# A change to a kernel

A Trainium2 kernel in raw Bass. Each change is traced through the code before it is run; then its result is given, and at the end why.

## The inputs

From the reference program:

~~~python
D_MODEL = 2048
BATCH = 1
SEQ = 128
DEPTH = 1
DEC_BATCH = 1
DEC_SEQ = 512
PAST_LEN = 128
GRID_W = 64
NA_HEADS = 8
NA_HEAD_DIM = 64
NA_WIDTH = NA_HEADS * NA_HEAD_DIM
NA_WIN_ROWS = 8
NA_WIN_COLS = 16
SG_GROUPS = 4
SG_GROUP_DIM = 128
SG_WIDTH = SG_GROUPS * SG_GROUP_DIM
SG_CHUNK = 128
RW_HEADS = 16
RW_HEAD_DIM = 64
RW_WIDTH = RW_HEADS * RW_HEAD_DIM
DECAY_LORA = 64
AAA_LORA = 64
GATE_LORA = 128
N_EXPERTS = 16
D_EXPERT = 1024
CAPACITY_FACTOR = 2
N_MOD = 6
NORM_EPS = 1e-6
GN_EPS = 64e-5
IN_COLS = 3 * NA_WIDTH + 2 * SG_WIDTH + 3 * RW_WIDTH + DECAY_LORA + AAA_LORA + GATE_LORA
kernel_name = 'hybrid_diffusion_natten_sgu_rwkv7_ec_step'
_drawn_inputs = setup_inputs
def setup_inputs(seed: int = 0) -> dict:
    key = jax.random.key(seed)
    ks = iter(jax.random.split(key, 40))
    L, D = DEPTH, D_MODEL
    def nrm(shape, scale):
        return scale * jax.random.normal(next(ks), shape, jnp.float32)
    return {
        'x_prompt': nrm((BATCH, SEQ, D), 1.0),
        'x_sample': nrm((DEC_BATCH, DEC_SEQ, D), 1.0),
        'cache_k': nrm((DEC_BATCH, L, PAST_LEN, NA_HEADS, NA_HEAD_DIM), 1.0),
        'cache_v': nrm((DEC_BATCH, L, PAST_LEN, NA_HEADS, NA_HEAD_DIM), 1.0),
        'state_wkv': nrm((DEC_BATCH, L, 2, RW_HEADS, RW_HEAD_DIM, RW_HEAD_DIM), 1.0),
        'c': nrm((DEC_BATCH, D), 1.0),
        'c_ctx': nrm((D,), 1.0),
        'w_ada': nrm((L, D, N_MOD * D), 0.5 * D ** -0.5),
        'b_ada': nrm((L, N_MOD * D), 0.02),
        'g_pre_mix': 1.0 + nrm((L, D), 0.02),
        'g_post_mix': 1.0 + nrm((L, D), 0.02),
        'g_pre_ffn': 1.0 + nrm((L, D), 0.02),
        'g_post_ffn': 1.0 + nrm((L, D), 0.02),
        'w_in': nrm((L, D, IN_COLS), D ** -0.5),
        'na_rpb': nrm((L, NA_HEADS, 2 * NA_WIN_ROWS - 1, 2 * NA_WIN_COLS - 1), 0.1),
        'sg_gain': 1.0 + nrm((L, SG_WIDTH), 0.02),
        'sg_w': nrm((L, SG_GROUPS, SG_CHUNK, SG_CHUNK), SG_CHUNK ** -0.5),
        'sg_b': 1.0 + nrm((L, SG_GROUPS, SG_CHUNK), 0.02),
        'rw_w0': jax.random.uniform(next(ks), (L, 2, RW_WIDTH), jnp.float32, -5.0, 0.0),
        'rw_w2': nrm((L, 2, DECAY_LORA, RW_WIDTH), 0.1 * DECAY_LORA ** -0.5),
        'rw_a0': nrm((L, 2, RW_WIDTH), 0.1),
        'rw_a2': nrm((L, 2, AAA_LORA, RW_WIDTH), 0.5 * AAA_LORA ** -0.5),
        'rw_g2': nrm((L, GATE_LORA, RW_WIDTH), GATE_LORA ** -0.5),
        'rw_kk': 0.85 + nrm((L, RW_WIDTH), 0.02),
        'rw_ka': 1.0 + nrm((L, RW_WIDTH), 0.02),
        'rw_rk': nrm((L, RW_HEADS, RW_HEAD_DIM), 0.1),
        'rw_ln_w': 1.0 + nrm((L, RW_WIDTH), 0.02),
        'rw_ln_b': nrm((L, RW_WIDTH), 0.02),
        'w_out': nrm((L, D, D), D ** -0.5),
        'w_router': nrm((L, D, N_EXPERTS), D ** -0.5),
        'w_gate': nrm((L, N_EXPERTS, D, D_EXPERT), D ** -0.5),
        'w_up': nrm((L, N_EXPERTS, D, D_EXPERT), D ** -0.5),
        'w_down': nrm((L, N_EXPERTS, D_EXPERT, D), D_EXPERT ** -0.5),
    }
def setup_inputs(seed=0):
    import zlib
    import numpy as np
    out = dict(_drawn_inputs(seed))
    spreads = {}
    factors = {'g_post_mix': 2.748,
     'g_post_ffn': 8.0,
     'na_rpb': 4.195,
     'sg_gain': 4.995,
     'sg_b': 3.567,
     'rw_w2': 6.546,
     'rw_kk': 3.505,
     'rw_ln_w': 4.347,
     'rw_ln_b': 8.0}
    for name, (base, spread) in spreads.items():
        noise = np.random.default_rng([zlib.crc32(name.encode()), seed]).standard_normal(out[name].shape)
        drawn = base * np.exp(spread * noise) if base else spread * noise
        out[name] = __import__('jax').numpy.asarray(drawn.astype(out[name].dtype))
    for name, factor in factors.items():
        out[name] = (out[name] * factor).astype(out[name].dtype)
    return out
~~~

## The kernel

This version passes the check below. Parts that the changes do not touch are left out, as marked.

~~~python
from contextlib import ExitStack
import numpy as np
import concourse.bass as bass
from concourse import mybir
F32 = mybir.dt.float32
ALU = mybir.AluOpType
ACT = mybir.ActivationFunctionType
AX_X = mybir.AxisListType.X
P = 128
D = 2048
KD = D // P
TP, TS = 128, 512
T = TP + TS
NT = T // P
GRID_W, NAH, DH = 64, 8, 64
# ... lines 16 to 19 left out
CK = 64
NCK = T // CK
NCP = TP // CK
NE, DE = 16, 1024
# ... lines 24 to 29 left out
NR = 2 * (TS // GRID_W) - 1
ZQ, ZK, ZU, ZR, ZKC, ZV, ZX = 0, 4, 8, 12, 20, 28, 36
# ... lines 32 to 34 left out
        self.eng, self.sem, self.n = eng, sem, 0
# ... lines 36 to 39 left out
def dram_ap(ap, offset, dims):
    return bass.AP(tensor=ap.tensor, offset=ap.offset + offset, ap=[list(d) for d in dims])
def bcast_rows(ap, offset, n, rows=P):
    return dram_ap(ap, offset, [[0, rows], [1, n]])
def block_modulation(nc, c, c_ctx, w_ada, b_ada, g_pre, vectors, rpb, x_prompt, x_sample, w_in, ident_d, par_d,
                     ident, cond_t, table, hT, gsc, shift, ring_in, w_got):
    NB, TILES = 8, 4
    GC = NB * 512
    RING = 4
    NV = sum(v_rows for _, v_rows in vectors)
    NR_ALL = NV + 3 * KD
    WB = 256
    X_AFTER = [0, 3, 6, 9, 12]
    X_TURN = [2, 5, 8, 11, 14]
    with ExitStack() as ctx:
        def sb(name, shape):
            return ctx.enter_context(nc.sbuf_tensor(name, shape, F32))
        def sem(name):
            return nc.alloc_semaphore(name)
        cond = sb("ada_cond", [2 * KD, P])
        cond_s = sb("ada_cond_silu", [2 * KD, P])
        cond_w = sb("ada_cond_w", [P, KD, 32])
        ring = sb("ada_ring", [P, RING, GC])
        rows = sb("ada_rows", [P, 2, 512])
# ... lines 64 to 68 left out
        acc = ctx.enter_context(nc.psum_tensor("ada_acc", [P, NB // TILES, 512], F32))
        turn = ctx.enter_context(nc.psum_tensor("ada_turn", [P, 512], F32))
        xps = ctx.enter_context(nc.psum_tensor("ada_xps", [P, 4, 512], F32))
# ... lines 72 to 77 left out
        ss_done, rs_done, turned, h_act, h_dve = (sem("ada_" + n) for n in ("ss", "rs", "xturned", "hact", "hdve"))
# ... lines 79 to 134 left out
        def _(pe):
            pe.wait_ge(silu_done, 1)
            pe.wait_ge(ident_made, 2)
            pe.transpose(turn[:, 0:2 * KD], cond_s[:], ident[0:2 * KD, 0:2 * KD]).then_inc(cond_turned, 1)
            pe.wait_ge(cond_ready, 2)
            pe.wait_ge(vec_in, 16 * (len(vectors) + 2))
            pe.transpose(turn[:, 2 * KD:2 * KD + NR_ALL], vrow[:], ident[0:NR_ALL, 0:NR_ALL]).then_inc(par_turned, 1)
            for k in range(KD):
                pe.wait_ge(w_in_sem[k % RING], 16 * (k // RING + 1))
                for b in range(NB):
                    mm = pe.matmul(acc[32 * (b % TILES):32 * (b % TILES) + 32, b // TILES, :], cond_w[:, k, :],
                                   ring[:, k % RING, b * 512:(b + 1) * 512], start=(k == 0), stop=(k == KD - 1))
                mm.then_inc(k_used, 1)
                if k in X_TURN:
                    t = X_TURN.index(k)
                    pe.wait_ge(rs_done, 3 * t + 3)
                    for q in range(4):
                        if t:
                            pe.wait_ge(h_dve if q % 2 else h_act, 2 * (t - 1) + q // 2 + 1)
                        for j in range(4):
                            kx = 4 * q + j
                            mm = pe.transpose(xps[:, q, j * P:(j + 1) * P], xt[:, t % 2, kx * P:(kx + 1) * P], ident[:])
                        mm.then_inc(turned, 1)
            pe.wait_ge(h_act, 2 * NT)
            pe.wait_ge(h_dve, 2 * NT)
            for part in range(2):
                pe.wait_ge(row_act if part else row_dve, 1)
                for q in range(4):
                    mm = pe.transpose(xps[:, part, q * P:(q + 1) * P], rows[:, part, q * P:(q + 1) * P], ident[:])
                mm.then_inc(mod_turned, 1)
        @block.vector
        def _(dve):
            link = Chain(dve, dchain).link
            dve.wait_ge(cond_turned, 1)
            nc.vector.tensor_copy(cond_t[:].rearrange("p c k -> p (c k)"), turn[:, 0:2 * KD]).then_inc(cond_ready, 1)
# ... lines 170 to 175 left out
            link(nc.vector.scalar_tensor_tensor(gain1[:], par[:, NV + KD:NV + 2 * KD], 1.0, gain, ALU.add, ALU.mult))
            for t in range(NT):
                dve.wait_ge(ss_done, 2 * t + 1)
                nc.vector.tensor_scalar(rstd[:, t:t + 1], ssq[:, t:t + 1], 1.0 / D, NORM_EPS, ALU.mult, ALU.add).then_inc(rs_done, 1)
                dve.wait_ge(ss_done, 2 * t + 2)
                nc.vector.reciprocal(rstd[:, t:t + 1], rr[:, t:t + 1]).then_inc(rs_done, 1)
                dve.wait_ge(rs_done, 3 * t + 2)
                nc.vector.tensor_scalar(xt[:, t % 2, :], xt[:, t % 2, :], rstd[:, t:t + 1], None, ALU.mult).then_inc(rs_done, 1)
                for q in (1, 3):
                    dve.wait_ge(turned, 4 * t + q + 1)
                    nc.vector.tensor_copy(hT[:, 4 * q:4 * q + 4, t * P:(t + 1) * P],
                                          xps[:, q, :].rearrange("p (k n) -> p k n", n=P)).then_inc(h_dve, 1)
            dve.wait_ge(k_used, KD)
            nc.vector.tensor_copy(rows[:, 0, :], acc[:, 0, :]).then_inc(row_dve, 1)
            def by_cond(part):
                return xps[:, part, :].rearrange("p (q j r) -> p r j q", q=4, j=TILES)[:, 0:2]
            def columns(v):
                return v.rearrange("p (j q) -> p j q", q=4).unsqueeze(1).to_broadcast([P, 2, TILES, 4])
            def whole(v):
                return v.rearrange("p c (j q) -> p c j q", q=4)
            dve.wait_ge(mod_turned, 1)
            link(nc.vector.tensor_tensor(whole(shift[:]), by_cond(0), columns(par[:, NV:NV + KD]), ALU.add))
# ... lines 198 to 392 stand in the diff
        def sb(name, shape):
            return ctx.enter_context(nc.sbuf_tensor(name, shape, F32))
        def sem(name):
            return nc.alloc_semaphore(name)
        ident = sb("gk_ident", [P, P])
        vs = sb("gk_vs", [P, NT, SGG, P])
        sq = sb("gk_sq", [P, NT, SGG, P])
        gain = sb("gk_gain", [P, SGG, P])
        ws = sb("gk_ws", [P, SGG, P])
        wst = sb("gk_wst", [P, SGG, P])
        brow = sb("gk_brow", [1, SGG, P])
        ones = sb("gk_ones", [1, P])
        ss, sr, rs = sb("gk_ss", [P, NT * SGG]), sb("gk_sr", [P, NT * SGG]), sb("gk_rs", [P, NT * SGG])
        eps = sb("gk_eps", [P, 2])
        ut = sb("gk_ut", [P, SGG, T])
# ... lines 408 to 411 left out
        k2 = sb("gk_k2", [P, PB, T])
        nrm = sb("gk_nrm", [P, NPAIR, T])
        ps = ctx.enter_context(nc.psum_tensor("gk_ps", [P, 8, 512], F32))
        par_in, k_in = sem("gk_parin"), (sem("gk_kin0"), sem("gk_kin1"))
        small_in, vs_in, ut_in = sem("gk_small"), sem("gk_vsin"), sem("gk_utin")
        made, made_eps = sem("gk_made"), sem("gk_mdeps")
# ... lines 418 to 423 left out
        def _(sp):
            sp.dma_start(par[:], par_d).then_inc(par_in, 16)
            for p in range(0, NPAIR, PB):
                sp.dma_start(kt[:, p:p + PB, :], z_d[ZKC + p:ZKC + p + PB].rearrange("g p t -> p g t")).then_inc(k_in[p // PB], 16)
            sp.dma_start(vs[:].rearrange("p t g c -> p t (g c)"), vs_d.rearrange("t p c -> p t c")).then_inc(vs_in, 16)
            sp.dma_start(ident[:], ident_d).then_inc(small_in, 16)
# ... lines 430 to 432 left out
            sp.dma_start(ut[:], z_d[ZU:ZU + SGG].rearrange("g p t -> p g t")).then_inc(ut_in, 16)
# ... lines 434 to 440 left out
        def _(pool):
            nc.gpsimd.memset(ones[:], 1.0)
            nc.gpsimd.memset(eps[:, 0:1], NORM_EPS)
            nc.gpsimd.memset(eps[:, 1:2], 1e-12).then_inc(made, 1)
        @block.tensor
        def _(pe):
            pe.wait_ge(made, 2)
            def sums(p0):
                for p in range(p0, p0 + PB):
# ... lines 450 to 454 left out
                    pe.matmul(ps[:, b + 1, 0:T - 512], blk[:], k2[:, p % PB, 512:T], start=True, stop=True).then_inc(sumd, 1)
# ... lines 456 to 459 left out
            for g in range(SGG):
                tr = pe.transpose(ps[:, 0, g * P:(g + 1) * P], ws[:, g, :], ident[:])
# ... lines 462 to 464 left out
            for g in range(SGG):
                if g >= 4:
                    pe.wait_ge(gated, 2 * (g - 3))
                for t in range(NT):
                    dst = ps[:, 4 + g, 0:P] if t == 0 else ps[:, g, (t - 1) * P:t * P]
                    pe.matmul(dst, vs[:, t, g, :], wst[:, g, :], start=True, stop=False)
                    mm = pe.matmul(dst, ones[:], brow[:, g, :], start=False, stop=True)
# ... lines 472 to 474 left out
        def _(act):
            act.wait_ge(made, 2)
            def flat(p):
# ... lines 478 to 529 left out
def block_attention(nc, z_d, v_d, cache_k, cache_v, ident_d, bias_d, o_d, new_k, new_v):
    GR = TS // GRID_W
    QS = DH ** -0.5
    NP, NB = NAH // 2, 8
    TILES = [1, 2, 3, 4, 0]
    PAIRS = [(p, t) for p in range(NP) for t in TILES]
    NPAIRS = len(PAIRS)
    HEADS = (slice(0, DH), slice(DH, P))
    BIASED = [(p, t, hh) for p, t in PAIRS for hh in range(2) if t]
    with ExitStack() as ctx:
        def sb(name, shape):
            return ctx.enter_context(nc.sbuf_tensor("at_" + name, shape, F32))
        def sem(name):
            return nc.alloc_semaphore("at_" + name)
        ident, colmask, none = sb("ident", [P, P]), sb("colmask", [P, GRID_W]), sb("none", [P, TP])
# ... lines 545 to 553 left out
        ps_o = ctx.enter_context(nc.psum_tensor("at_ps_o", [P, 2, 512], F32))
        once, made, bias_ready, q_ready, pre_turned, kct_ready = (sem(n) for n in ("once", "made", "biasrdy", "qready", "preturned", "kctr"))
# ... lines 556 to 578 left out
            def load_bias(n):
                p, t, hh = BIASED[n]
                if n >= NB:
                    sp.wait_ge(maxed, unit_of(n - NB) + 1)
                for r2 in range(2):
                    row = (2 * p + hh) * NR + (GR - 1) - 2 * (t - 1) - r2
                    sp.dma_start(bias[r2 * GRID_W:(r2 + 1) * GRID_W, n % NB, 0:TS].rearrange("c (r k) -> c r k", k=GRID_W),
                                 toep[row:row + GR].rearrange("r c k -> c r k")).then_inc(bias_in[n % NB], 16)
# ... lines 587 to 798 left out
    ORDER = [list(range(NCK)), list(range(NCP))[::-1] + list(range(NCP, NCK))[::-1]]
# ... lines 800 to 813 left out
    index = {j: n for n, j in enumerate(plan)}
# ... lines 815 to 827 left out
        def sb(name, shape):
            return ctx.enter_context(nc.sbuf_tensor("rw_" + name, shape, F32))
        def sem(name):
            return nc.alloc_semaphore("rw_" + name)
# ... lines 832 to 858 left out
        once_in, loads, loads_free, made = sem("once"), sem("loads"), sem("loadsfree"), sem("made")
# ... lines 860 to 876 left out
            def load(p):
                for dst, row in ((rt, ZR), (kt, ZKC), (vt, ZV)):
                    sp.dma_start(dst[:], z_d[bass.ds(row + p, 1)].rearrange("o p t -> p (o t)")).then_inc(loads, 16)
                sp.dma_start(kk[:], kk_d[bass.ds(p, 1)].rearrange("o p t -> p (o t)")).then_inc(loads, 16)
                for d in range(2):
                    sp.dma_start(wa2[0:64, d, :], w2[0, d, :, bass.ds(p * P, P)]).then_inc(loads, 16)
                    sp.dma_start(wa2[64:P, d, :], a2[0, d, :, bass.ds(p * P, P)]).then_inc(loads, 16)
                    sp.dma_start(sin[:, d, :], state[d, bass.ds(2 * p, 2)].rearrange("o v k -> (o v) k")).then_inc(loads, 16)
            def store(p):
                for d in range(2):
                    sp.wait_ge(w_ev, (2 * p + d) * NCK + NCP + 1)
                    sp.dma_start(state_out[d, bass.ds(2 * p, 2)].rearrange("o v k -> (o v) k"), fo[:, d, :]).then_inc(fo_out, 16)
                sp.wait_ge(osum_done, p + 2)
                sp.dma_start(o_raw_d[bass.ds(p, 1)].rearrange("o p t -> p (o t)"), osum[:]).then_inc(o_out, 16)
# ... lines 891 to 1256 left out
    slabs, slot = KD - res, n % len(ring_in)
# ... lines 1258 to 1263 left out
        def sb(name, shape):
            return ctx.enter_context(nc.sbuf_tensor("ro_" + name, shape, F32))
        def sem(name):
            return nc.alloc_semaphore("ro_" + name)
# ... lines 1268 to 1271 left out
        ps = [ctx.enter_context(nc.psum_tensor(f"ro_{n}", [P, 1024], F32)) for n in ("mean", "var", "bonus", "gate")]
        once, made, sx_done, ch = sem("once"), sem("made"), sem("sx"), sem("ch")
        loads = (sem("load0"), sem("load1"))
        meaned, centred, squared, vard, rsd, rk_done, bonused, done, out = (sem(n) for n in
            ("meaned", "centred", "squared", "vard", "rsd", "rk", "bonused", "done", "out"))
# ... lines 1277 to 1359 left out
        def sb(name, shape):
            return ctx.enter_context(nc.sbuf_tensor("om_" + name, shape, F32))
        def sem(name):
            return nc.alloc_semaphore("om_" + name)
        ident, wr, eps = sb("ident", [P, P]), sb("wr", [P, KD, NE]), sb("eps", [P, 1])
# ... lines 1365 to 1372 left out
        ps = ctx.enter_context(nc.psum_tensor("om_ps", [P, 8, 512], F32))
        once, made, o_in, w_used = sem("once"), sem("made"), sem("oin"), sem("used")
# ... lines 1375 to 1530 left out
def load_expert(sp, weights, ring, slot_in, e, r, n, used=None):
    w_gate, w_up, w_down = weights
    slot = n % len(slot_in)
# ... lines 1534 to 1536 left out
        src = w[0, e, (r // 2) * 256:(r // 2 + 1) * 256, :].rearrange("o (p k) f -> p (o k) f", p=P)
        dst = ring[:, slot, :].rearrange("p (k f) -> p k f", k=2)
    else:
        src = w_down[0, e, (r - 16) * P:(r - 15) * P, :].rearrange("o p f -> p (o f)")
        dst = ring[:, slot, :]
# ... lines 1542 to 1547 left out
        def sb(name, shape, dt=F32):
            return ctx.enter_context(nc.sbuf_tensor("se_" + name, shape, dt))
        wk = sb("wk", [NE, T])
        top, at = sb("top", [NE, ROWS]), sb("at", [NE, ROWS], mybir.dt.uint32)
        row = sb("row", [NE, ROWS])
        zero = sb("zero", [P, D])
        ps = ctx.enter_context(nc.psum_tensor("se_ps", [P, 512], F32))
        once, found, turned, done, zeroed, out = (nc.alloc_semaphore("se_" + n) for n in ("once", "found", "turned", "done", "zeroed", "out"))
# ... lines 1556 to 1590 left out
def block_experts(nc, tok, gate, h2_d, ident, weights, ring, slot_in, ffn_d):
    RING = len(slot_in)
    GU, DN = 16, 8
    PER = GU + DN
    M = CAPS + CAPP
    GROUPS = (slice(0, 32), slice(32, 64), slice(64, M))
    with ExitStack() as ctx:
        def sb(name, shape):
            return ctx.enter_context(nc.sbuf_tensor("ex_" + name, shape, F32))
        def sem(name):
            return nc.alloc_semaphore("ex_" + name)
# ... lines 1602 to 1605 left out
        ps = ctx.enter_context(nc.psum_tensor("ex_ps", [P, 8, 512], F32))
# ... lines 1607 to 1649 left out
        def _(pe):
# ... lines 1651 to 1688 left out
            def down(e, n0, it, between=None):
# ... lines 1690 to 1694 left out
                for k in range(8):
                    slot_ready(n0 + k, it)
                    w = ring[:, (n0 + k) % RING]
                    for c in range(3):
# ... lines 1699 to 1701 left out
                        mm = pe.matmul(ps[96:96 + rows.stop - rows.start, 3 + c, :], hidt[:, k, rows], w[:, 3 * 512:4 * 512], start=(k == 0), stop=(k == 7))
# ... lines 1703 to 1719 left out
            base = GU + (NE - 2) * PER
# ... lines 1721 to 1727 left out
        def _(act):
# ... lines 1729 to 1765 left out
            base = GU + (NE - 2) * PER
# ... lines 1767 to 1771 left out
        def _(dve):
# ... lines 1773 to 1805 left out
            base = GU + (NE - 2) * PER
# ... lines 1807 to 1810 left out
def block_final(nc, x1_d, ffn_d, mod_d, g_post_ffn, y_prompt, y_sample):
    with ExitStack() as ctx:
        def sb(name, shape):
            return ctx.enter_context(nc.sbuf_tensor("fi_" + name, shape, F32))
        def sem(name):
            return nc.alloc_semaphore("fi_" + name)
        g2, gp = sb("g2", [P, 2, D]), sb("gp", [P, D])
        x, f, junk, st, eps = sb("x", [P, NT, D]), sb("f", [P, NT, D]), sb("junk", [P, D]), sb("st", [P, NT, 3]), sb("eps", [P, 1])
        once, made, ss, done, out = (sem(n) for n in ("once", "made", "ss", "done", "out"))
        loads = [sem(f"load{t}") for t in range(NT)]
        block = ctx.enter_context(nc.Block())
        @block.sync
        def _(sp):
# ... lines 1824 to 1826 left out
            for t in range(NT):
                sp.wait_ge(done, t + 1)
                sp.dma_start(y_prompt[0] if t == 0 else y_sample[0, (t - 1) * P:t * P, :], x[:, t, :]).then_inc(out, 16)
            sp.wait_ge(out, 16 * NT)
        @block.gpsimd
        def _(pool):
            pool.dma_start(gp[:], bcast_rows(g_post_ffn, 0, D)).then_inc(once, 16)
            for cnd in range(2):
                pool.dma_start(g2[:, cnd, :], bcast_rows(mod_d, cnd * 6 * D + 5 * D, D)).then_inc(once, 16)
        @block.scalar
        def _(act):
            act.wait_ge(made, 1)
            for t in range(NT):
# ... lines 1840 to 1842 left out
                nc.scalar.activation(st[:, t, 1:2], st[:, t, 0:1], ACT.Sqrt, scale=1.0 / D, bias=eps[:]).then_inc(ss, 1)
        @block.vector
        def _(dve):
            link = Chain(dve, nc.alloc_semaphore("fi_ch")).link
            nc.vector.memset(eps[:], NORM_EPS).then_inc(made, 1)
            dve.wait_ge(once, 48)
            for cnd in range(2):
                last = nc.vector.tensor_tensor(g2[:, cnd, :], g2[:, cnd, :], gp[:], ALU.mult)
            link(last)
            for t in range(NT):
# ... lines 1853 to 1855 left out
                nc.vector.tensor_tensor(x[:, t, :], x[:, t, :], f[:, t, :], ALU.add).then_inc(done, 1)
def trunk(nc, a, s):
    with nc.cleanup_on_exit():
        trunk_mixers(nc, a, s)
    trunk_experts(nc, a, s)
def trunk_mixers(nc, a, s):
    def channel_rows(ap):
        if ap.shape[-1] == DH:
            return ap.rearrange("a (k two) d -> (a k) (two d)", two=2)
        return ap.rearrange("a (k p) -> (a k) p" if len(ap.shape) == 2 else "a b (k p) -> (a b k) p", p=P)
    vectors = [(channel_rows(a[n]), NPAIR * (2 if n in ("rw_w0", "rw_a0") else 1))
               for n in ("rw_kk", "rw_ka", "rw_rk", "rw_ln_w", "rw_ln_b", "rw_w0", "rw_a0")]
    with ExitStack() as ctx:
        def sb(name, shape):
            return ctx.enter_context(nc.sbuf_tensor("head_" + name, shape, F32))
        ident, cond_t, table = sb("ident", [P, P]), sb("cond_t", [P, 2, KD]), sb("table", [NAH * NR, W2])
        hT, gsc, shift, ring_in = sb("hT", [P, KD, T]), sb("gsc", [P, 2, KD]), sb("shift", [P, 2, KD]), sb("ring_in", [P, 2, KD, 256])
# ... lines 1873 to 1879 stand in the diff
    block_attention(nc, s["z"], s["v"], a["cache_k"].rearrange(flat), a["cache_v"].rearrange(flat), s["ident"],
                    s["bias"], s["o"], a["new_cache_k"].rearrange(flat), a["new_cache_v"].rearrange(flat))
    states = "a b d h v k -> (a b d) h v k"
    block_rwkv(nc, s["z"], s["kk"], s["par"], a["rw_w2"], a["rw_a2"], a["state_wkv"].rearrange(states), s["ident"],
               s["o_raw"], a["new_state_wkv"].rearrange(states))
def trunk_experts(nc, a, s):
    with ExitStack() as ctx:
        w_res = ctx.enter_context(nc.sbuf_tensor("w_out_res", [P, 3, D], F32))
        w_ring = ctx.enter_context(nc.sbuf_tensor("w_out_ring", [P, 6, D], F32))
        res_in, ring_in = nc.alloc_semaphore("w_out_res_in"), [nc.alloc_semaphore(f"w_out_ring_in{i}") for i in range(6)]
        block_rwkv_output(nc, s["z"], s["o_raw"], s["par"], a["rw_g2"], a["w_out"], w_res, w_ring, res_in, ring_in, s["o"])
        block_output_and_middle(nc, s["o"], a["w_out"], w_res, w_ring, res_in, ring_in, s["mod"], a["g_post_mix"], a["g_pre_ffn"],
                                a["x_prompt"], a["x_sample"], a["w_router"], s["ident"], s["x1"], s["h2"], s["afft"])
    with ExitStack() as ctx:
        ring = ctx.enter_context(nc.sbuf_tensor("experts_ring", [P, 12, 2048], F32))
        tok = ctx.enter_context(nc.sbuf_tensor("experts_tok", [CAPS + CAPP, NE], mybir.dt.uint32))
        gate = ctx.enter_context(nc.sbuf_tensor("experts_gate", [CAPS + CAPP, NE], F32))
        ident = ctx.enter_context(nc.sbuf_tensor("experts_ident", [P, P], F32))
        slot_in = [nc.alloc_semaphore(f"experts_slot{i}") for i in range(12)]
        weights = (a["w_gate"], a["w_up"], a["w_down"])
        block_select(nc, s["afft"], s["ident"], ident, weights, ring, slot_in, tok, gate, s["ffn"])
        block_experts(nc, tok, gate, s["h2"], ident, weights, ring, slot_in, s["ffn"])
# ... lines 1902 to 1919 left out
    for name, shape in _OUTS:
# ... lines 1921 to 1925 left out
~~~

## The check

Each version is built for the chip and then run in the instruction-level simulator with its race detector on. The run must end, and the outputs must be finite and agree with the reference within bounds. A version can fail by a data race, a semaphore race, a deadlock, NaN or inf, wrong values, a read of memory that it has not written, or a refusal by the build. The simulator fills memory that was never written with NaN and refuses most reads of bytes that still belong to an earlier tile. The race detector takes semaphore waits and drains, with what follows from them, as order. Queue order serves between TensorE's matmuls and transposes, except in the row-tile case below; on another engine it does not order a compute instruction's write after an earlier compute instruction's read, whatever the distance. It also counts as data races, when nothing orders them, two engines on one PSUM bank and 32-partition quadrant, reads included; two matmuls from different row tiles of one tiling mode into one bank and quadrant; and two Pool instructions in which different Q7 cores both read or both write the same 16 partitions, the cores being counted from each operand's start partition. A wait on an engine's compute instruction covers its earlier compute instructions. Most reads of SBUF or PSUM bytes last written under another tensor's name are refused, padding included.

## Change 1, to the kernel above

~~~diff
--- before.py
+++ after.py
@@ -198,195 +198,303 @@
             dve.wait_ge(mod_turned, 2)
             link(nc.vector.tensor_tensor(whole(gsc[:]), by_cond(1), columns(gain), ALU.mult))
             link(nc.vector.tensor_tensor(whole(gsc[:]), whole(gsc[:]), columns(gain1[:]), ALU.add))
-def block_projection(nc, w_in, w_ada, b_ada, cond, table, hT, gsc, shift, ring, w_got, bias_d, mod_d, z_d, v_d, vs_d):
-    MC, MG0 = 1024, 3
+def block_projection(nc, w_in, w_ada, b_ada, cond, table, ident, hT, gsc, shift, ring, w_got, bias_d, mod_d, z_d, v_d, vs_d):
+    MC = 1024
     NMG = 4 * D // MC
-    MR = 4
+    MR = 2
+    PER = 12
     WB = 256
     NBLK = NCOL // WB
-    KINDS = "zzvzs" + "z" * 7
-    H0 = 5
-    ZROW = [ZQ, ZK, None, ZU, None]
+    KH, TH = KD // 2, T // 2
+    NST = 3
+    SPECIAL = {4: (v_d, 0), 5: (v_d, 1), 8: (vs_d, 0), 9: (vs_d, 1)}
+    SPEC = sorted(SPECIAL)
+    ZROW = {0: ZQ, 1: ZQ + 2, 2: ZK, 3: ZK + 2, 6: ZU, 7: ZU + 2}
+    ZROW.update({b: ZR + 2 * (b - 10) for b in range(10, NBLK)})
+    SEQ = []
+    for b in range(NBLK):
+        SEQ.append((b, "cols"))
+        if b - 1 in SPECIAL:
+            SEQ.append((b - 1, "rows"))
+    SEQ_OF = {what: i for i, what in enumerate(SEQ)}
+    def stored(i):
+        return SEQ[i][1] == "rows" or SEQ[i][0] not in SPECIAL
+    def stores_by(i):
+        return sum(stored(j) for j in range(i % NST, i + 1, NST))
+    def group_end(g):
+        return (32 * g + 31) // PER
+    ORDER = ("p1", "p6", "p7", "p5", "p2", "p4", "p3")
+    USES = []
+    for b in range(NBLK):
+        USES.append(("p1", b))
+        if b - 1 in SPECIAL:
+            USES.extend((f"rows{n}", b - 1) for n in range(3))
+        USES.extend(("sum", g) for g in range(NMG) if group_end(g) + 1 == b)
+        USES.extend((name, b) for name in ORDER[1:])
+    USE_OF = {what: i for i, what in enumerate(USES)}
     with ExitStack() as ctx:
         def sb(name, shape):
-            return ctx.enter_context(nc.sbuf_tensor(name, shape, F32))
+            return ctx.enter_context(nc.sbuf_tensor("pj_" + name, shape, F32))
         def sem(name):
-            return nc.alloc_semaphore(name)
-        stage = sb("pj_stage", [P, 4, 768])
-        m_ring = sb("pj_mring", [P, MR, 2, MC])
-        m_acc = sb("pj_macc", [P, NMG, 2, MC])
-        pick = sb("pj_pick", [P, 2, 32])
-        m_rows = sb("pj_mrows", [P, 4, 512])
+            return nc.alloc_semaphore("pj_" + name)
+        t1, t2, t4 = (sb(n, [P, KH, TH]) for n in ("t1", "t2", "t4"))
+        s1, s2, s4 = (sb(n, [P, 2, KH, P]) for n in ("s1", "s2", "s4"))
+        stage = sb("stage", [P, NST, 2, T])
+        m_ring = sb("mring", [P, MR, 2, MC])
+        m_acc = sb("macc", [P, 2, 2, MC])
+        ones = sb("ones", [P, 32])
+        m_rows = sb("mrows", [P, 2, 512])
         ps = ctx.enter_context(nc.psum_tensor("pj_ps", [P, 8, 512], F32))
-        h_act, h_dve, table_out = sem("pj_hact"), sem("pj_hdve"), sem("pj_tabout")
-        col_done, ev_act, ev_dve = sem("pj_col"), sem("pj_evact"), sem("pj_evdve")
-        out_sem = [sem(f"pj_out{i}") for i in range(4)]
-        m_got = [sem(f"pj_mgot{i}") for i in range(MR)]
-        mac, m_bias, picked, m_summed, m_added, m_out = (sem("pj_" + n) for n in ("mac", "mbias", "picked", "msum", "madded", "mout"))
+        h_act, h_dve, t_ready, sums_pool, sums = (sem(n) for n in ("hact", "hdve", "tready", "sumspool", "sums"))
+        prod, p1c, c11, u2, u3, u4, c22, c21, c12 = (sem(n) for n in ("prod", "p1c", "c11", "u2", "u3", "u4", "c22", "c21", "c12"))
+        rows_turned, rows_done, table_out = sem("rowsturned"), sem("rowsdone"), sem("tabout")
+        out_sem = [sem(f"out{i}") for i in range(NST)]
+        m_got = [sem(f"mgot{i}") for i in range(MR)]
+        mac, m_bias, made, m_summed, m_added, m_out = (sem(n) for n in ("mac", "mbias", "made", "msum", "madded", "mout"))
         block = ctx.enter_context(nc.Block())
-        def w_cols(b):
-            return w_in[0, :, bass.ds(b * WB, WB)].rearrange("(k p) n -> p k n", p=P)
-        def group_of(h):
-            return h - MG0 if not isinstance(h, int) or MG0 <= h < MG0 + NMG else None
-        def m_cols(ap, j, row_stride):
-            return dram_ap(ap, 2 * D + 512 * j, [[row_stride, 2], [D, 4], [1, 512]])
-        def over_blocks(eng, body, first=0):
-            for h in range(first, H0):
-                for half in range(2):
-                    body(h, half, KINDS[h])
-            with eng.Fori(H0, NBLK // 2) as h:
-                for half in range(2):
-                    body(h, half, "z")
-            body(NBLK // 2, 0, "z")
+        def a_part(b, i, j):
+            return ring[:, b % 2, j * KH:(j + 1) * KH, i * P:(i + 1) * P]
+        def b_part(i, j):
+            return hT[:, i * KH:(i + 1) * KH, j * TH:(j + 1) * TH]
+        def c_part(b, i, j):
+            return stage[:, SEQ_OF[(b, "cols")] % NST, i, j * TH:(j + 1) * TH]
+        def bank(name, n):
+            return ps[:, USE_OF[(name, n)] % 8, :]
+        def m_row(ap, g, j, row_stride):
+            return dram_ap(ap, 2 * D + MC * g + 512 * (j // 2) + row_stride * (j % 2), [[0, 1], [1, 512]])
         @block.sync
         def _(sp):
-            sp.wait_ge(picked, 1)
-            for j in range(4):
-                sp.dma_start(m_rows[32 * j:32 * j + 2], m_cols(b_ada, j, 0)).then_inc(m_bias, 16)
-            def load(h, half, kind):
-                sp.wait_ge(col_done, 4 * h + 2 * half - 2)
-                sp.dma_start(ring[:, half, :, :], w_cols(2 * h + half)).then_inc(w_got[half], 16)
-                g = group_of(h)
-                if g is not None:
-                    for i in range(4 * half, 4 * half + 4):
-                        if not isinstance(g, int) or 8 * g + i >= MR:
-                            sp.wait_ge(mac, 4 * (8 * g + i - MR + 1))
-                        src = w_ada[0, 2 * i * P:(2 * i + 2) * P, bass.ds(2 * D + g * MC, MC)].rearrange("(k p) n -> p k n", p=P)
-                        sp.dma_start(m_ring[:, i % MR], src).then_inc(m_got[i % MR], 16)
-            over_blocks(sp, load, first=1)
-            sp.wait_ge(m_added, 4)
-            for j in range(4):
-                sp.dma_start(m_cols(mod_d, j, 6 * D), m_rows[32 * j:32 * j + 2]).then_inc(m_out, 16)
-            sp.wait_ge(m_out, 64)
+            def pair(i):
+                if i >= MR:
+                    sp.wait_ge(mac, 4 * (i - MR + 1))
+                g, k2 = i // 8, i % 8
+                src = w_ada[0, 2 * k2 * P:(2 * k2 + 2) * P, 2 * D + g * MC:2 * D + (g + 1) * MC].rearrange("(k p) n -> p k n", p=P)
+                sp.dma_start(m_ring[:, i % MR], src).then_inc(m_got[i % MR], 16)
+            def load_bias(g):
+                if g >= 2:
+                    sp.wait_ge(m_out, 64 * (g - 1))
+                for j in range(4):
+                    sp.dma_start(m_rows[32 * j:32 * j + 1, g % 2, :], m_row(b_ada, g, j, 0)).then_inc(m_bias, 16)
+            def store_mod(g):
+                sp.wait_ge(m_added, g + 1)
+                for j in range(4):
+                    sp.dma_start(m_row(mod_d, g, j, 6 * D), m_rows[32 * j:32 * j + 1, g % 2, :]).then_inc(m_out, 16)
+            sp.wait_ge(made, 2)
+            for b in range(NBLK):
+                if 2 <= b + 1 < NBLK:
+                    sp.wait_ge(prod, 7 * b)
+                    sp.dma_start(ring[:, (b + 1) % 2], w_in[0, :, (b + 1) * WB:(b + 2) * WB].rearrange("(k p) n -> p k n", p=P)).then_inc(w_got[(b + 1) % 2], 16)
+                for g in range(NMG):
+                    if group_end(g) + 2 == b:
+                        store_mod(g)
+                for i in range(PER // 4 * b, min(PER // 4 * (b + 1), 8 * NMG)):
+                    pair(i)
+                    if i % 8 == 0:
+                        load_bias(i // 8)
+            for g in range(NMG):
+                if group_end(g) + 2 >= NBLK:
+                    store_mod(g)
+            sp.wait_ge(m_out, 64 * NMG)
         @block.gpsimd
         def _(pool):
-            def store(h, half, kind):
-                for j in range(2):
-                    slot, n = 2 * half + j, 4 * h + 2 * half + j
-                    pool.wait_ge(ev_act, n + 1)
-                    pool.wait_ge(ev_dve, n + 1)
-                    if kind == "z":
-                        row = ZROW[h] if isinstance(h, int) and h < H0 else ZR + 4 * (h - H0)
-                        pool.dma_start(z_d[bass.ds(row + 2 * half + j, 1)].rearrange("o p n -> p (o n)"),
-                                       stage[:, slot, 0:T]).then_inc(out_sem[slot], 16)
-                    else:
-                        dst = v_d if kind == "v" else vs_d
-                        t0, t1 = ((0, 2), (2, 5))[j]
-                        pool.dma_start(dst[t0:t1, :, half * WB:(half + 1) * WB].rearrange("t p c -> p t c"),
-                                       stage[:, slot, 0:WB * (t1 - t0)].rearrange("p (t c) -> p t c", c=WB)).then_inc(out_sem[slot], 16)
+            nc.gpsimd.memset(ones[:], 1.0).then_inc(made, 1)
+            nc.gpsimd.memset(m_rows[:], 0.0).then_inc(made, 1)
+            pool.wait_ge(w_got[0], 16)
+            nc.gpsimd.tensor_tensor(s1[:, 0], a_part(0, 1, 0), a_part(0, 1, 1), ALU.add).then_inc(sums_pool, 1)
+            pool.wait_ge(sums_pool, 1)
+            nc.gpsimd.tensor_tensor(s2[:, 0], s1[:, 0], a_part(0, 0, 0), ALU.subtract).then_inc(sums_pool, 1)
+            nc.gpsimd.tensor_tensor(a_part(0, 1, 0), a_part(0, 0, 0), a_part(0, 1, 0), ALU.subtract).then_inc(sums_pool, 1)
+            pool.wait_ge(sums_pool, 2)
+            nc.gpsimd.tensor_tensor(s4[:, 0], a_part(0, 0, 1), s2[:, 0], ALU.subtract).then_inc(sums_pool, 1)
             def expand(i):
                 r = i * NR
                 pool.dma_start(bias_d[r:r + NR].rearrange("r (c w) -> r c w", w=W2),
                                table[r:r + NR, :].unsqueeze(1).to_broadcast([NR, GRID_W, W2])).then_inc(table_out, 16)
-            def store_expand(h, half, kind):
-                store(h, half, kind)
-                if isinstance(h, int) and 2 * h + half < NAH:
-                    expand(2 * h + half)
-            over_blocks(pool, store_expand)
+            for i, (b, kind) in enumerate(SEQ):
+                slot = i % NST
+                if kind == "rows":
+                    pool.wait_ge(rows_done, SPEC.index(b) + 1)
+                    dst, half = SPECIAL[b]
+                    pool.dma_start(dst[:, :, half * WB:(half + 1) * WB].rearrange("t p c -> p t c"),
+                                   stage[:, slot].rearrange("p a t -> p (a t)").rearrange("p (t c) -> p t c", c=WB)).then_inc(out_sem[slot], 16)
+                elif b not in SPECIAL:
+                    pool.wait_ge(c11, b + 1)
+                    pool.wait_ge(c12, b + 1)
+                    pool.dma_start(z_d[ZROW[b]:ZROW[b] + 2].rearrange("g p t -> p g t"), stage[:, slot]).then_inc(out_sem[slot], 16)
+                if kind == "cols" and b < NAH:
+                    expand(b)
             pool.wait_ge(table_out, 16 * NAH)
-            for s in range(4):
-                pool.wait_ge(out_sem[s], 16 * len([n for n in range(2 * NBLK) if n % 4 == s]))
+            for s in range(NST):
+                pool.wait_ge(out_sem[s], 16 * sum(stored(i) for i in range(s, len(SEQ), NST)))
         @block.scalar
         def _(act):
             for k in range(0, KD, 2):
                 nc.scalar.activation(hT[:, k, TP:T], hT[:, k, TP:T], ACT.Identity, scale=gsc[:, 1, k:k + 1], bias=shift[:, 1, k:k + 1])
                 nc.scalar.activation(hT[:, k, 0:TP], hT[:, k, 0:TP], ACT.Identity, scale=gsc[:, 0, k:k + 1],
                                      bias=shift[:, 0, k:k + 1]).then_inc(h_act, 1)
-            def evacuate(h, half, kind):
-                for j in range(2):
-                    n, slot, base = 4 * h + 2 * half + j, 2 * half + j, 4 * half
-                    act.wait_ge(col_done, n + 1)
-                    if not isinstance(h, int) or h:
-                        act.wait_ge(out_sem[slot], 16 * h)
-                    if kind == "z":
-                        a = nc.scalar.copy(stage[:, slot, TP:T], ps[:, base + 2 * j, :])
-                    elif j == 0:
-                        a = nc.scalar.copy(stage[:, slot, 0:WB], ps[:, base, 0:WB])
+            def slot_free(i):
+                if i >= NST:
+                    if stored(i - NST):
+                        act.wait_ge(out_sem[i % NST], 16 * stores_by(i - NST))
                     else:
-                        a = nc.scalar.copy(stage[:, slot, 0:2 * WB], ps[:, base + 2, :])
-                    a.then_inc(ev_act, 1)
-            over_blocks(act, evacuate)
+                        act.wait_ge(rows_turned, SPEC.index(SEQ[i - NST][0]) + 1)
+            for b in range(NBLK):
+                slot_free(SEQ_OF[(b, "cols")])
+                act.wait_ge(prod, 7 * b + 1)
+                nc.scalar.copy(c_part(b, 0, 0), bank("p1", b)[:, 0:TH]).then_inc(p1c, 1)
+                if b - 1 in SPECIAL:
+                    i = SEQ_OF[(b - 1, "rows")]
+                    slot_free(i)
+                    act.wait_ge(rows_turned, SPEC.index(b - 1) + 1)
+                    flat = stage[:, i % NST].rearrange("p a t -> p (a t)")
+                    for n in range(3):
+                        width = min(2 * WB, NT * WB - 2 * n * WB)
+                        a = nc.scalar.copy(flat[:, 2 * n * WB:2 * n * WB + width], bank(f"rows{n}", b - 1)[:, 0:width])
+                    a.then_inc(rows_done, 1)
         @block.vector
         def _(dve):
-            nc.vector.memset(m_rows[:], 0.0)
-            nc.vector.memset(pick[:, 0, 0:1], 1.0)
-            nc.vector.memset(pick[:, 0, 1:32], 0.0)
-            nc.vector.memset(pick[:, 1, 0:1], 0.0)
-            nc.vector.memset(pick[:, 1, 1:2], 1.0)
-            nc.vector.memset(pick[:, 1, 2:32], 0.0).then_inc(picked, 1)
             for k in range(1, KD, 2):
                 nc.vector.tensor_scalar(hT[:, k, TP:T], hT[:, k, TP:T], gsc[:, 1, k:k + 1], shift[:, 1, k:k + 1], ALU.mult, ALU.add)
                 nc.vector.tensor_scalar(hT[:, k, 0:TP], hT[:, k, 0:TP], gsc[:, 0, k:k + 1], shift[:, 0, k:k + 1],
                                         ALU.mult, ALU.add).then_inc(h_dve, 1)
-            def evacuate(h, half, kind):
-                for j in range(2):
-                    n, slot, base = 4 * h + 2 * half + j, 2 * half + j, 4 * half
-                    g = group_of(h)
-                    if g is not None:
-                        for k in range(8 * half + 4 * j, 8 * half + 4 * j + 4):
-                            accumulate(g, k)
-                    dve.wait_ge(col_done, n + 1)
-                    if not isinstance(h, int) or h:
-                        dve.wait_ge(out_sem[slot], 16 * h)
-                    if kind == "z":
-                        a = nc.vector.tensor_copy(stage[:, slot, 0:TP], ps[:, base + 2 * j + 1, 0:TP])
-                    elif j == 0:
-                        a = nc.vector.tensor_copy(stage[:, slot, WB:2 * WB], ps[:, base + 1, 0:WB])
-                    else:
-                        a = nc.vector.tensor_copy(stage[:, slot, 2 * WB:3 * WB], ps[:, base + 3, 0:WB])
-                    a.then_inc(ev_dve, 1)
-            def accumulate(g, k):
-                w = m_ring[:, (k // 2) % MR, k % 2, :]
-                for cnd in range(2):
-                    acc = m_acc[:, bass.ds(g, 1), cnd, :].rearrange("p o n -> p (o n)")
-                    scalar = cond[:, cnd * KD + k:cnd * KD + k + 1]
-                    if k % 2 == 0 and cnd == 0:
-                        dve.wait_ge(m_got[(k // 2) % MR], 32 * g + 16 * (k // 8) + 16)
+            dve.wait_ge(h_act, KH)
+            dve.wait_ge(h_dve, KH)
+            nc.vector.tensor_tensor(t1[:], b_part(0, 1), b_part(0, 0), ALU.subtract).then_inc(t_ready, 1)
+            dve.wait_ge(t_ready, 1)
+            nc.vector.tensor_tensor(t2[:], b_part(1, 1), t1[:], ALU.subtract).then_inc(t_ready, 1)
+            nc.vector.tensor_tensor(b_part(0, 1), b_part(1, 1), b_part(0, 1), ALU.subtract).then_inc(t_ready, 1)
+            dve.wait_ge(t_ready, 2)
+            nc.vector.tensor_tensor(t4[:], b_part(1, 0), t2[:], ALU.subtract).then_inc(t_ready, 1)
+            def accumulate(b, n):
+                for q in range(PER * b + 2 * n, PER * b + 2 * n + 2):
+                    if q >= 32 * NMG:
+                        return
+                    g, k, cnd = q // 32, q % 32 // 2, q % 2
+                    i = q // 4
+                    w, acc, scalar = m_ring[:, i % MR, k % 2, :], m_acc[:, g % 2, cnd, :], cond[:, cnd * KD + k:cnd * KD + k + 1]
+                    if q % 4 == 0:
+                        dve.wait_ge(m_got[i % MR], 16 * (i // MR + 1))
                     if k == 0:
+                        if g >= 2 and cnd == 0:
+                            dve.wait_ge(m_summed, g - 1)
                         a = nc.vector.tensor_scalar(acc, w, scalar, None, ALU.mult)
                     else:
-                        dve.wait_ge(mac, 32 * g + 2 * k + cnd - 1)
+                        dve.wait_ge(mac, q - 1)
                         a = nc.vector.scalar_tensor_tensor(acc, w, scalar, acc, ALU.mult, ALU.add)
                     a.then_inc(mac, 1)
-            over_blocks(dve, evacuate)
-            dve.wait_ge(m_bias, 64)
-            for b in range(4):
-                dve.wait_ge(m_summed, b + 1)
-                nc.vector.tensor_tensor(m_rows[:, b, :], ps[:, 4 + b, :], m_rows[:, b, :], ALU.add).then_inc(m_added, 1)
+            def sums_of(b, which):
+                s, base = b % 2, 4 * (b - 1)
+                if which == 0:
+                    dve.wait_ge(w_got[s], 16 * (b // 2 + 1))
+                    dve.wait_ge(prod, 7 * (b - 1))
+                    nc.vector.tensor_tensor(s1[:, s], a_part(b, 1, 0), a_part(b, 1, 1), ALU.add).then_inc(sums, 1)
+                    dve.wait_ge(sums, base + 1)
+                    nc.vector.tensor_tensor(s2[:, s], s1[:, s], a_part(b, 0, 0), ALU.subtract).then_inc(sums, 1)
+                else:
+                    nc.vector.tensor_tensor(a_part(b, 1, 0), a_part(b, 0, 0), a_part(b, 1, 0), ALU.subtract).then_inc(sums, 1)
+                    dve.wait_ge(sums, base + 2)
+                    nc.vector.tensor_tensor(s4[:, s], a_part(b, 0, 1), s2[:, s], ALU.subtract).then_inc(sums, 1)
+            def add(dst, one, name, b, done):
+                nc.vector.tensor_tensor(dst, one, bank(name, b)[:, 0:TH], ALU.add).then_inc(done, 1)
+            for b in range(NBLK):
+                q11, q12, q21, q22 = (c_part(b, i, j) for i in range(2) for j in range(2))
+                accumulate(b, 0)
+                dve.wait_ge(p1c, b + 1)
+                dve.wait_ge(prod, 7 * b + 2)
+                add(q12, q11, "p6", b, u2)
+                accumulate(b, 1)
+                dve.wait_ge(u2, b + 1)
+                dve.wait_ge(prod, 7 * b + 3)
+                add(q21, q12, "p7", b, u3)
+                accumulate(b, 2)
+                for g in range(NMG):
+                    if group_end(g) + 1 == b:
+                        dve.wait_ge(m_summed, g + 1)
+                        dve.wait_ge(m_bias, 64 * (g + 1))
+                        nc.vector.tensor_tensor(m_rows[:, g % 2, :], m_rows[:, g % 2, :], bank("sum", g), ALU.add).then_inc(m_added, 1)
+                dve.wait_ge(u3, b + 1)
+                dve.wait_ge(prod, 7 * b + 4)
+                add(q22, q21, "p5", b, c22)
+                add(q12, q12, "p5", b, u4)
+                if b + 1 < NBLK:
+                    sums_of(b + 1, 0)
+                accumulate(b, 3)
+                dve.wait_ge(prod, 7 * b + 5)
+                add(q11, q11, "p2", b, c11)
+                if b + 1 < NBLK:
+                    sums_of(b + 1, 1)
+                accumulate(b, 4)
+                dve.wait_ge(prod, 7 * b + 6)
+                add(q21, q21, "p4", b, c21)
+                accumulate(b, 5)
+                dve.wait_ge(u4, b + 1)
+                dve.wait_ge(prod, 7 * b + 7)
+                add(q12, q12, "p3", b, c12)
         @block.tensor
         def _(pe):
-            def multiply(h, half, kind):
-                base = 4 * half
-                pe.wait_ge(w_got[half], 16 * (h + 1))
-                if not isinstance(h, int) or h:
-                    pe.wait_ge(ev_act, 4 * h + 2 * half - 2)
-                    pe.wait_ge(ev_dve, 4 * h + 2 * half - 2)
-                for j in range(2):
-                    if kind == "z":
-                        for dst, t0, t1 in ((ps[:, base + 2 * j, :], TP, T), (ps[:, base + 2 * j + 1, 0:TP], 0, TP)):
-                            for k in range(KD):
-                                if isinstance(h, int) and h + half + j == 0 and t1 == T:
-                                    pe.wait_ge(h_dve if k % 2 else h_act, k // 2 + 1)
-                                mm = pe.matmul(dst, ring[:, half, k, j * P:(j + 1) * P], hT[:, k, t0:t1],
-                                               start=(k == 0), stop=(k == KD - 1))
+            def free_bank(name, n):
+                i = USE_OF[(name, n)] - 8
+                if i >= 0:
+                    was, m = USES[i]
+                    readers = {"p1": p1c, "p6": u2, "p7": u3, "p5": u4, "p2": c11, "p4": c21, "p3": c12, "sum": m_added}
+                    if was in readers:
+                        pe.wait_ge(readers[was], m + 1)
                     else:
-                        for t, bank, c0 in (((0, 0, 0), (1, 1, 0)), ((2, 2, 0), (3, 2, WB), (4, 3, 0)))[j]:
-                            for k in range(KD):
-                                mm = pe.matmul(ps[:, base + bank, c0:c0 + WB], hT[:, k, t * P:(t + 1) * P], ring[:, half, k, :],
-                                               start=(k == 0), stop=(k == KD - 1))
-                    mm.then_inc(col_done, 1)
-            over_blocks(pe, multiply)
-            pe.wait_ge(picked, 1)
-            pe.wait_ge(mac, 32 * NMG)
-            pe.wait_ge(ev_act, 2 * (NBLK - 1))
-            pe.wait_ge(ev_dve, 2 * (NBLK - 1))
-            for b in range(4):
-                for cnd in range(2):
-                    for j in range(4):
-                        g, c0 = (4 * b + j) // 2, 512 * (j % 2)
-                        mm = pe.matmul(ps[32 * j:32 * j + 32, 4 + b, :], pick[:, cnd, :], m_acc[:, g, cnd, c0:c0 + 512],
-                                       start=(cnd == 0), stop=(cnd == 1))
+                        pe.wait_ge(rows_done, SPEC.index(m) + 1)
+            def product(name, b, a, h):
+                free_bank(name, b)
+                for k in range(KH):
+                    if b == 0 and name == "p1":
+                        pe.wait_ge(h_dve if k % 2 else h_act, k // 2 + 1)
+                    mm = pe.matmul(bank(name, b)[:, 0:TH], a[:, k, :], h[:, k, :], start=(k == 0), stop=(k == KH - 1))
+                mm.then_inc(prod, 1)
+            def summed(b, i):
+                if b == 0:
+                    pe.wait_ge(sums_pool, i)
+                else:
+                    pe.wait_ge(sums, 4 * (b - 1) + i)
+            def rows_of(b):
+                pe.wait_ge(c11, b + 1)
+                pe.wait_ge(c12, b + 1)
+                for t in range(NT):
+                    if t % 2 == 0:
+                        free_bank(f"rows{t // 2}", b)
+                    for cc in range(2):
+                        c0 = (t % 2) * WB + cc * P
+                        tr = pe.transpose(bank(f"rows{t // 2}", b)[:, c0:c0 + P], stage[:, SEQ_OF[(b, "cols")] % NST, cc, t * P:(t + 1) * P], ident[:])
+                tr.then_inc(rows_turned, 1)
+            def modulation_sums(g):
+                free_bank("sum", g)
+                pe.wait_ge(made, 2)
+                pe.wait_ge(mac, 32 * (g + 1))
+                for j in range(4):
+                    mm = pe.matmul(bank("sum", g)[32 * j:32 * j + 32, :], ones[:], m_acc[:, g % 2, j % 2, 512 * (j // 2):512 * (j // 2) + 512],
+                                   start=True, stop=True)
                 mm.then_inc(m_summed, 1)
+            for b in range(NBLK):
+                s = b % 2
+                pe.wait_ge(w_got[s], 16 * (b // 2 + 1))
+                product("p1", b, a_part(b, 0, 0), b_part(0, 0))
+                if b - 1 in SPECIAL:
+                    rows_of(b - 1)
+                for g in range(NMG):
+                    if group_end(g) + 1 == b:
+                        modulation_sums(g)
+                if b == 0:
+                    pe.wait_ge(t_ready, 2)
+                summed(b, 2)
+                product("p6", b, s2[:, s], t2[:])
+                if b == 0:
+                    pe.wait_ge(t_ready, 3)
+                summed(b, 3)
+                product("p7", b, a_part(b, 1, 0), b_part(0, 1))
+                product("p5", b, s1[:, s], t1[:])
+                product("p2", b, a_part(b, 0, 1), b_part(1, 0))
+                if b == 0:
+                    pe.wait_ge(t_ready, 4)
+                product("p4", b, a_part(b, 1, 1), t4[:])
+                summed(b, 4)
+                product("p3", b, s4[:, s], b_part(1, 1))
 def block_gating_and_keys(nc, z_d, vs_d, sg_gain, sg_w, sg_b, ident_d, par_d, kk_d, o_d):
     PB = 4
     with ExitStack() as ctx:
@@ -1873,7 +1981,7 @@
         w_got = [nc.alloc_semaphore(f"head_w_in{i}") for i in range(2)]
         block_modulation(nc, a["c"], a["c_ctx"], a["w_ada"], a["b_ada"], a["g_pre_mix"], vectors, a["na_rpb"], a["x_prompt"], a["x_sample"],
                          a["w_in"], s["ident"], s["par"], ident, cond_t, table, hT, gsc, shift, ring_in, w_got)
-        block_projection(nc, a["w_in"], a["w_ada"], a["b_ada"], cond_t[:].rearrange("p c k -> p (c k)"), table, hT, gsc, shift, ring_in, w_got,
+        block_projection(nc, a["w_in"], a["w_ada"], a["b_ada"], cond_t[:].rearrange("p c k -> p (c k)"), table, ident, hT, gsc, shift, ring_in, w_got,
                          s["bias"], s["mod"], s["z"], s["v"], s["vs"])
     block_gating_and_keys(nc, s["z"], s["vs"], a["sg_gain"], a["sg_w"], a["sg_b"], s["ident"], s["par"], s["kk"], s["o"])
     flat = "a b c h d -> (a b c) (h d)"
~~~

### Trace

1. Hunks, in the diff's order.
- `block_projection` signature: `ident` is added.
- Constants: `MR = 2`, `PER = 12`, `KH`, `TH`, `NST = 3`, and the lists `SEQ` and `USES`.
- Buffers: `t1,t2,t4`, `s1,s2,s4`, a 3-slot `stage`, a 2-slot `m_ring`, `m_acc` and `m_rows`, plus `ones`. `pick` goes.
- Semaphores: mostly new, among them `c22` and a single `m_bias` for all groups.
- sync: weights, pairs, `load_bias`, `store_mod`.
- gpsimd: memsets, block 0 sums, stores.
- scalar: `p1` copies and row copies.
- vector: `t*`, accumulation, sums, combinations.
- tensor: seven products, transposes and modulation sums through rotating banks.
- Call site: `ident` is passed.

2. Sizes. The columns are 1536+1024+3072+256 = 5888, so `NBLK` = 23. `KH` = 8, `TH` = 320, `NMG` = 8. The new `pj_` tensors take 30720+24576+15360+16384+16384+128+4096 = 107648 bytes per partition; the old ones took 119040. The total shrinks, and a product of 320 fp32 (1280 bytes) fits a 2 KiB bank.

3. Is the arithmetic right? S1 = A21+A22, S2 = S1−A11, S3 = A11−A21 (in place), S4 = A12−S2. T1 = B12−B11, T2 = B22−T1, T3 = B22−B12 (in place), `t4` = B21−T2. `t4` is the negative of the usual T4, so `add(q21, q21, "p4", ...)` rightly adds. q12 = P1+P6, q21 = q12+P7, q22 = q21+P5, q12 += P5, q11 = P1+P2, q21 += P4, q12 += P3. All four quarters are correct.

4. Are the in-place writes ordered? T3 follows `dve.wait_ge(t_ready, 1)`, which covers the read of B12 by T1. On Pool, `wait_ge(sums_pool, 1)` precedes the write of `a_part(0,1,0)`. On Vector, `dve.wait_ge(sums, base + 1)` precedes S3. `p6` waits for sum 2, `p7` for 3, `p3` for 4. Ring refill waits `prod` 7b, after all of block b−1. Closed.

5. Stage slots. `SEQ` has 27 entries: 4 cols is 4, 5 cols is 5, 4 rows is 6, 6 cols is 7, 5 rows is 8. Entry 8 shares slot 2 with its source, entry 5; `slot_free(8)` waits `rows_turned` 2, after the transposes into PSUM. Entry 7 waits `rows_turned` 1. Entry 16 waits `out_sem[1]` for the stores of 1, 7 and 13, which is 48. Vector's writes follow `p1c`, itself after `slot_free`. Pool's wait on `c12`, Vector's last combination of a block, covers the other quarters.

6. Banks. `USES` follows the tensor engine's order, with rows before sum at b = 6. At ordinary trips p6 of block b+1 takes the bank of p1 of block b and waits `p1c`. P5's two readers end with `u4`; row banks wait `rows_done`, sum banks `m_added`. No two engines meet in a bank there.

7. Does progress stop? Pair i waits `mac` 4(i−1): pair 2 at b = 0 waits 4, which Vector reaches in block 0. `group_end` is 2, 5, 7, 10, 13, 15, 18, 21. Sum 0 is issued at b = 3 and needs `mac` 32; block 2 ends at 36. Sum 7 comes at b = 22, inside the loop. `load_bias(2)` comes in trip 5, after `store_mod(0)` in trip 4; `load_bias(7)` in trip 18, after `store_mod(5)` in trip 17. No cycle shows.

8. `m_bias`. `load_bias(g)` issues four DMAs with `.then_inc(m_bias, 16)`, and Vector waits `dve.wait_ge(m_bias, 64 * (g + 1))` at b = `group_end(g) + 1`. Is group 1's load held until group 0's wait has passed? Group 0 is loaded at sync trip 0 and waited for at Vector trip 3. `load_bias(1)` follows pair 8, at sync trip 2. Before it stand `prod` 14 and `mac` 28, both reachable before Vector's trip 3. The guard on `m_out` applies only when `g >= 2`. Nothing on sync waits for `m_bias`.

9. So eight DMAs, 128 counts, can have been issued when Vector waits for 64. Three finished DMAs of group 0 and one of group 1 meet that wait by count. The Trainium skill, in DMA: Bandwidth & Descriptors, says completion is not FIFO per issuing engine and asks for one semaphore per in-flight slot, since a later DMA's increments can fill an earlier one's count. The next groups overlap too: `load_bias(2)` is issued at trip 5, before the wait for 128 at Vector trip 6; its guard, `m_out` 64, only proves group 0 done. This is a semaphore race.

10. Do the other DMA counters have the same fault? `m_got` has one per ring slot and a pair is reissued only after `mac`. `w_got` refills after `prod`. `out_sem` refills after ACT's wait. At `load_bias(3)`, `m_out` is awaited at 128 when exactly stores 0 and 1 have been issued, and likewise later. These close.

11. Vector's write after read on q21. `add(q22, q21, "p5", b, c22)` reads q21; `add(q21, q21, "p4", b, c21)` writes it later. `c22` is never awaited. For b < 22, `sums_of(b + 1, 0)` waits on an s1 issued after q22, which covers the read. At b = 22 there is no `sums_of`, and `accumulate` returns since q starts at 264, above 256. The only waits between are `prod` 159 and 160; in block 22 `p2` and `p4` wait on block 21's `c11` and `c21`. Nothing orders the write after the read, in the last block only.

12. Modulation sums. `ones` and `m_acc` give rows at partitions 32j, with condition j % 2 and half j // 2, as in `m_row`. `m_rows` is zeroed by Pool, and sync waits `made` 2 before loading it. `m_acc` reuse waits `m_summed` g−1. Closed.

13. Weighing. One fault stands, `m_bias`, met at Vector's block 3, and one pair without order, the q21 overwrite, met only at block 22. The first needs no particular block shape and the guards do not remove it. The forecast is a failure by a semaphore race on `m_bias`.

Verdict before the run: it fails with a semaphore race (chance of passing: 5 in 100).

### Result

The version failed with a semaphore race.

~~~text
SemaphoreRace: DVE (I-1160) waits for semaphore $154 pj_mbias >= 64, which can be met by SP (I-522) (incremented it to 16), SP (I-523) (incremented it to 32), SP (I-524) (incremented it to 48), SP (I-525) (incremented it to 64) and also by SP (I-545) (incremented it to 80), SP (I-546) (incremented it to 96), SP (I-547) (incremented it to 112), SP (I-548) (incremented it to 128): on hardware the wait may pass after either.
~~~

## Trying a fix

Step 9 found it: SP I-522 to I-525 are `load_bias(0)`, I-545 to I-548 `load_bias(1)`, and DVE I-1160 waits for 64 of their shared 128. Each parity needs its own counter. Step 11's q21 overwrite also gets a wait on `c22`.

~~~diff
--- before.py
+++ after.py
@@ -251,5 +251,6 @@
         out_sem = [sem(f"out{i}") for i in range(NST)]
         m_got = [sem(f"mgot{i}") for i in range(MR)]
-        mac, m_bias, made, m_summed, m_added, m_out = (sem(n) for n in ("mac", "mbias", "made", "msum", "madded", "mout"))
+        m_bias = [sem(f"mbias{i}") for i in range(2)]
+        mac, made, m_summed, m_added, m_out = (sem(n) for n in ("mac", "made", "msum", "madded", "mout"))
         block = ctx.enter_context(nc.Block())
         def a_part(b, i, j):
@@ -275,5 +276,5 @@
                     sp.wait_ge(m_out, 64 * (g - 1))
                 for j in range(4):
-                    sp.dma_start(m_rows[32 * j:32 * j + 1, g % 2, :], m_row(b_ada, g, j, 0)).then_inc(m_bias, 16)
+                    sp.dma_start(m_rows[32 * j:32 * j + 1, g % 2, :], m_row(b_ada, g, j, 0)).then_inc(m_bias[g % 2], 16)
             def store_mod(g):
                 sp.wait_ge(m_added, g + 1)
@@ -411,5 +412,5 @@
                     if group_end(g) + 1 == b:
                         dve.wait_ge(m_summed, g + 1)
-                        dve.wait_ge(m_bias, 64 * (g + 1))
+                        dve.wait_ge(m_bias[g % 2], 64 * (g // 2 + 1))
                         nc.vector.tensor_tensor(m_rows[:, g % 2, :], m_rows[:, g % 2, :], bank("sum", g), ALU.add).then_inc(m_added, 1)
                 dve.wait_ge(u3, b + 1)
@@ -426,4 +427,5 @@
                 accumulate(b, 4)
                 dve.wait_ge(prod, 7 * b + 6)
+                dve.wait_ge(c22, b + 1)
                 add(q21, q21, "p4", b, c21)
                 accumulate(b, 5)
~~~

Group g+2 loads only after `m_out` proves group g stored, hence after Vector's wait and add for g. Each parity therefore has four loads pending at most, and its targets 64, 128, 192 and 256 match its four groups. `c22` reaches b + 1 before the q21 write, so that wait cannot block. One more semaphore is needed, and space is unchanged. A fault hidden behind the first is the main remaining risk. Chance of passing: 85 in 100.

The patched version passed the check.

The run confirms the split of `m_bias`, which cures the race; `m_out`, still one semaphore, passed too. It was not run on a chip. The wait on `c22` rests on step 11, where nothing orders the write after the read. That hunk only adds order, holding the write until q22's read is done. The change is otherwise kept.

## Why change 1 failed

The Trainium skill's page on DMA decides it: one semaphore per in-flight slot, since a later DMA's completions can fill an earlier one's count. On a chip the skill reports stale data from such sharing in one trn2 test program. The earlier kernel loaded its biases once, four DMAs for a single wait of 64, so nothing later could fill it.

The trace in hindsight. Steps 8 and 9 decided it, with the right semaphore, groups and counts; the sizes, `group_end` values, trips and `mac` totals recount correctly. The counts of step 11 stand (`prod` 159 and 160, 264 above 256), and between q22's read of q21 and the q21 write in block 22 the printed code shows no wait that covers the read. The first run stopped at `m_bias`, and the patched version puts the wait in, so its pass says nothing of step 11. It does bear out steps 3 to 7, 10 and 12 on values, banks, slots, progress and the single `m_out`.

To carry over. When one load becomes a repeated, double-buffered load, check for each wait whether the next group's DMAs on the same semaphore can be issued both before that wait has passed and before the DMAs that it counts are known to be complete; a reuse guard that starts only at the third group does not hold back the second.
